# A change to a kernel

A Trainium2 kernel in Tile. Each change is traced through the code before it is run; then its result is given, and at the end why.

## The inputs

From the reference program:

~~~python
D_MODEL = 1024
BATCH = 1
SEQ = 512
DEPTH = 2
D_BRANCH = 512
D_MIX = 3 * D_BRANCH
A_HEADS = 4
A_QK_DIM = 64
A_V_DIM = 2 * A_QK_DIM
A_QK_COLS = A_HEADS * 2 * A_QK_DIM
A_V_COLS = A_HEADS * A_V_DIM
B_HEADS = 4
B_QK_DIM = 64
B_V_DIM = 128
B_QK_COLS = B_HEADS * B_QK_DIM
B_V_COLS = B_HEADS * B_V_DIM
RET_CHUNK = 128
ROPE_BASE = 10000.0
C_GROUPS = 4
C_GROUP_DIM = D_BRANCH // C_GROUPS
POOL_WINDOWS = (2, 4, 8, 16)
NUM_BUCKETS = 32
MAX_DISTANCE = 128
Q_BLOCK = 128
EPS = 1e-6
COLUMN_SIZES = (A_QK_COLS, A_QK_COLS, A_V_COLS, D_BRANCH,
                B_QK_COLS, B_QK_COLS, B_V_COLS, D_BRANCH,
                D_BRANCH, D_BRANCH)
D_IN = 2 * A_QK_COLS + A_V_COLS + 2 * B_QK_COLS + B_V_COLS + 4 * D_BRANCH
kernel_name = "hybrid_diffattn_retention_pool_encoder"
_drawn_inputs = setup_inputs
def setup_inputs(seed: int = 0) -> dict:
    key = jax.random.key(seed)
    ks = jax.random.split(key, 11)
    x = jax.random.normal(ks[0], (BATCH, SEQ, D_MODEL), jnp.float32)
    norm_w = 1.0 + 0.05 * jax.random.normal(ks[1], (DEPTH, D_MODEL), jnp.float32)
    w_in = jax.random.normal(ks[2], (DEPTH, D_MODEL, D_IN), jnp.float32) * D_MODEL ** -0.5
    diff_lambda = 0.1 * jax.random.normal(ks[3], (DEPTH, 4, A_QK_DIM), jnp.float32)
    diff_subln_w = 1.0 + 0.05 * jax.random.normal(ks[4], (DEPTH, A_V_DIM), jnp.float32)
    e = jnp.stack([5.0 + jnp.arange(B_HEADS, dtype=jnp.float32),
                   5.5 + jnp.arange(B_HEADS, dtype=jnp.float32)])
    ret_decay_logit = (jnp.log(jnp.power(2.0, e) - 1.0)[None]
                       + 0.05 * jax.random.normal(ks[5], (DEPTH, 2, B_HEADS), jnp.float32))
    pool_w = jax.random.normal(ks[6], (DEPTH, C_GROUPS, C_GROUP_DIM, C_GROUP_DIM), jnp.float32) * C_GROUP_DIM ** -0.5
    pool_scale = 0.5 + 0.1 * jax.random.normal(ks[7], (DEPTH, D_BRANCH), jnp.float32)
    w_out = jax.random.normal(ks[8], (DEPTH, D_MIX, D_MODEL), jnp.float32) * D_MIX ** -0.5
    rel_bias = 0.1 * jax.random.normal(ks[9], (NUM_BUCKETS, A_HEADS), jnp.float32)
    final_norm_w = 1.0 + 0.05 * jax.random.normal(ks[10], (D_MODEL,), jnp.float32)
    return {'x': x, 'norm_w': norm_w, 'w_in': w_in, 'diff_lambda': diff_lambda,
            'diff_subln_w': diff_subln_w, 'ret_decay_logit': ret_decay_logit,
            'pool_w': pool_w, 'pool_scale': pool_scale, 'w_out': w_out,
            'rel_bias': rel_bias, 'final_norm_w': final_norm_w}
def setup_inputs(seed=0):
    import zlib
    import numpy as np
    out = dict(_drawn_inputs(seed))
    spreads = {}
    factors = {'diff_lambda': 4.214, 'diff_subln_w': 3.336}
    for name, (base, spread) in spreads.items():
        noise = np.random.default_rng([zlib.crc32(name.encode()), seed]).standard_normal(out[name].shape)
        drawn = base * np.exp(spread * noise) if base else spread * noise
        out[name] = __import__('jax').numpy.asarray(drawn.astype(out[name].dtype))
    for name, factor in factors.items():
        out[name] = (out[name] * factor).astype(out[name].dtype)
    return out
~~~

## The kernel

This version passes the check below.

~~~python
import math
from contextlib import ExitStack
import numpy as np
import concourse.bass as bass
import concourse.tile as tile
from concourse import mybir
from concourse._compat import with_exitstack
F32 = mybir.dt.float32
F32R = mybir.dt.float32r
AF = mybir.ActivationFunctionType
ALU = mybir.AluOpType
AX = mybir.AxisListType
P = 128
S = 512
D = 1024
KD = D // P
NT = S // P
DEPTH = 2
EPS = 1e-6
WINDOWS = (2, 4, 8, 16)
AQ, AK, AV, AG, BQ, BK, BV, BG, CU, CG = 0, 512, 1024, 1536, 2048, 2304, 2560, 3072, 3584, 4096
WBUFS = 5
PADL = 8
START = "k0 k1 k2 x0 k3 x1 k4 x2 k5 x3 I k6 k7 R V"
UW = PADL + S + 8
HALF = (slice(0, 512), slice(512, 1024))
ORDERS = [
    "bv t0 t1 t2 bqk0 bg0 cu0 cg0 B0 bg1 B1 Cy0 bqk1 cu1 cg1 bg2 B2 Cy1 cu2 cg2 bg3 B3 Cy2 cu3 cg3 qk0 av ag0 qk1 ag1 A0 Cy3 oTU0 oTU1 Am0 qk2 ag2 A1 Am1 qk3 ag3 A2 Am2 A3 oRS0 oRS1 oP0 Am3 oQ0 oPQ1",
    "bv bqk0 bg0 cu0 cg0 B0 bg1 B1 Cy0 bqk1 cu1 cg1 bg2 B2 Cy1 cu2 cg2 bg3 B3 Cy2 cu3 cg3 qk0 av ag0 qk1 ag1 A0 Cy3 oTU0 oTU1 Am0 qk2 ag2 A1 Am1 qk3 ag3 A2 Am2 A3 oRS0 oRS1 oP0 Am3 oQ0 oPQ1",
]
ORDERS = [o.split() for o in ORDERS]
PAIRS = {"P": ("A", 0), "Q": ("A", 2), "R": ("B", 0), "S": ("B", 2), "T": ("C", 0), "U": ("C", 2)}
HIGH = {"A": 2000, "Am": 2000, "B": 300}
def _axes(text):
    out, group = [], None
    for w in text.replace("(", " ( ").replace(")", " ) ").split():
        if w == "(":
            group = []
        elif w == ")":
            out.append(group)
            group = None
        elif group is not None:
            group.append(w)
        else:
            out.append([w])
    return out
class View:
    def __init__(self, base, p0, p1, idx, steps):
        self.base, self.p0, self.p1, self.idx, self.steps = base, p0, p1, idx, steps
    def __getitem__(self, key):
        key = key if isinstance(key, tuple) else (key,)
        a, b, _ = key[0].indices(self.p1 - self.p0)
        return View(self.base, self.p0 + a, self.p0 + b, self.idx[key[1:]], self.steps + (("get", key),))
    def bitcast(self, dt):
        return View(self.base, self.p0, self.p1, self.idx, self.steps + (("bitcast", dt),))
    def rearrange(self, pattern, **sizes):
        if self.base.space == "dram":
            return View(self.base, self.p0, self.p1, self.idx, self.steps + (("rearrange", pattern, sizes),))
        lhs, rhs = (_axes(t) for t in pattern.split("->"))
        dims = {}
        for group, n in zip(lhs[1:], self.idx.shape):
            known = 1
            for g in group:
                known *= sizes.get(g, 1)
            for g in group:
                dims[g] = sizes.get(g, n // known)
        flat = [g for group in lhs[1:] for g in group]
        want = [g for group in rhs[1:] for g in group]
        idx = self.idx.reshape([dims[g] for g in flat]).transpose([flat.index(g) for g in want])
        idx = idx.reshape([math.prod(dims[g] for g in group) for group in rhs[1:]])
        return View(self.base, self.p0, self.p1, idx, self.steps + (("rearrange", pattern, sizes),))
    def partition_broadcast(self, n):
        return View(self.base, self.p0, self.p1, self.idx, self.steps + (("pbroadcast", n),))
    def window(self, row, first, pattern):
        return View(self.base, self.p0, self.p1, self.idx, self.steps + (("window", row, first, pattern),))
    def spread(self, n):
        return View(self.base, self.p0, self.p1, np.repeat(self.idx[..., None], n, -1), self.steps + (("spread", n),))
    def mask(self):
        if self.base.space == "dram":
            return 1
        m = np.zeros(self.base.free, np.uint8)
        m[self.idx.reshape(-1)] = 1
        return int.from_bytes(np.packbits(m).tobytes(), "big")
    def resolve(self):
        t = self.base.real
        for step in self.steps:
            if step[0] == "get":
                t = t[step[1]]
            elif step[0] == "bitcast":
                t = t.bitcast(step[1])
            elif step[0] == "rearrange":
                t = t.rearrange(step[1], **step[2])
            elif step[0] == "pbroadcast":
                t = t.partition_broadcast(step[1])
            elif step[0] == "spread":
                t = bass.AP(t.tensor, t.offset, [list(d) for d in t.ap] + [[0, step[1]]])
            else:
                t = bass.AP(t.tensor, t[step[1]:step[1] + 1, :].offset + step[2], step[3])
        return t
class Base:
    def __init__(self, space, tag, shape, bufs, dt):
        self.space, self.tag, self.shape, self.bufs, self.dt = space, tag, list(shape), bufs, dt
        self.free = math.prod(shape[1:])
        self.writes, self.reads, self.left, self.slot, self.real, self.chain = [], [], 0, None, None, None
        self.last = {}
class Op:
    __slots__ = ("engine", "method", "args", "kw", "deps", "users", "bases", "prio", "need", "ready", "end", "time",
                 "hold", "unit", "banks", "nb", "start", "inst")
LATENCY = {("PE", "PE"): 0, ("DVE", "DVE"): 127, ("ACT", "ACT"): 0, ("POOL", "POOL"): 60, ("SP", "SP"): 0,
           ("PE", "DVE"): 196, ("PE", "ACT"): 196, ("DVE", "PE"): 260, ("ACT", "PE"): 260, ("POOL", "DVE"): 60}
def latency(a, b):
    return LATENCY.get((a, b), 130)
class Recorder:
    def __init__(self):
        self.ops, self.boost, self.unit = [], 0, ""
        for name, engine in (("tensor", "PE"), ("vector", "DVE"), ("scalar", "ACT"), ("gpsimd", "POOL"), ("sync", "SP")):
            setattr(self, name, _Engine(self, name, engine))
    def tile(self, space, tag, shape, bufs, dt):
        b = Base(space, tag, shape, bufs, dt)
        return View(b, 0, shape[0], np.arange(b.free).reshape(shape[1:]), ())
    def add(self, name, engine, method, args, kw):
        op = Op()
        op.engine, op.method, op.args, op.kw = engine, (name, method), args, kw
        op.prio, op.unit = len(self.ops) - self.boost, self.unit
        outs = [args[0]] + ([kw["accum_out"]] if "accum_out" in kw else [])
        ins = [v for v in list(args[1:]) + [x for k, x in kw.items() if k != "accum_out"] if isinstance(v, View)]
        deps, bases = {}, []
        for views, write in ((ins, False), (outs, True)):
            for v in views:
                if not isinstance(v, View):
                    continue
                b, m = v.base, v.mask()
                if b not in bases:
                    bases.append(b)
                def hits(entries):
                    return [e for e in entries if e[1] < v.p1 and v.p0 < e[2] and e[3] & m]
                for e in hits(b.writes) + (hits(b.reads) if write else []):
                    if e[0] is not op:
                        deps[id(e[0])] = e[0]
                entry = (op, v.p0, v.p1, m)
                if write:
                    def covered(e):
                        return v.p0 <= e[1] and e[2] <= v.p1 and not e[3] & ~m and e[0] is not op
                    b.writes = [e for e in b.writes if not covered(e)] + [entry]
                    b.reads = [e for e in b.reads if not covered(e)]
                else:
                    b.reads.append(entry)
        if engine == "PE":
            b = outs[0].base
            if b.chain is not None:
                deps[id(b.chain)] = b.chain
            b.chain = op
        for b in bases:
            b.left += 1
        op.bases, op.deps, op.users = bases, list(deps.values()), []
        op.time, op.hold = cost(engine, method, args, kw)
        self.ops.append(op)
    def schedule(self):
        for op in self.ops:
            op.need, op.ready, op.end = len(op.deps), 0, None
            for d in op.deps:
                d.users.append(op)
        fifo, slots = {}, {}
        tile_ops = {}
        for op in self.ops:
            op.nb = len(op.bases)
            for b in op.bases:
                if id(b) not in tile_ops:
                    tile_ops[id(b)] = []
                    fifo.setdefault(b.tag, []).append((b, tile_ops[id(b)]))
                    slots.setdefault(b.tag, [(0, i, {}) for i in range(b.bufs)])
                tile_ops[id(b)].append(op)
        heads = {t: 0 for t in fifo}
        free = {e: 584 for e in ("PE", "DVE", "ACT", "POOL", "SP")}
        pools = {e: [] for e in free}
        bus, queue, order = 0, [], []
        def enable(op):
            if op.need == 0 and op.nb == 0:
                pools[op.engine].append(op)
        def grant(tag):
            q = fifo[tag]
            while heads[tag] < len(q) and slots[tag]:
                b, ops = q[heads[tag]]
                slots[tag].sort(key=lambda s: s[:2])
                _, b.slot, last = slots[tag].pop(0)
                heads[tag] += 1
                for op in ops:
                    for e, t in last.items():
                        op.ready = max(op.ready, t + latency(e, op.engine))
                    op.nb -= 1
                    enable(op)
        for tag in fifo:
            grant(tag)
        def ready(op):
            t = op.ready
            for b in op.banks:
                for e, end in b.last.items():
                    if e != op.engine:
                        t = max(t, end + latency(e, op.engine))
            return t
        for op in self.ops:
            op.banks = [b for b in op.bases if b.space == "psum"]
        while len(order) < len(self.ops):
            best = None
            for e, pl in pools.items():
                if pl:
                    t = max(free[e], min(ready(op) for op in pl))
                    if best is None or t < best[0]:
                        best = (t, e)
            assert best is not None, "the order of the units leaves every engine waiting"
            t, e = best
            pl = pools[e]
            op = min((o for o in pl if ready(o) <= t + SLACK[e]), key=lambda o: o.prio)
            pl.remove(op)
            start = max(t, ready(op))
            op.start = start
            free[e] = start + op.hold
            if e == "SP":
                bus = max(bus, start + 1100) + op.time
                op.end = bus + 908
                queue.append(op.end)
                if len(queue) >= QUEUE:
                    free[e] = max(free[e], queue[-QUEUE])
            else:
                op.end = start + op.time
            order.append(op)
            for b in op.bases:
                b.left -= 1
                b.last[e] = max(b.last.get(e, 0), op.end)
                if b.left == 0:
                    slots[b.tag].append((max(b.last.values()), b.slot, b.last))
                    grant(b.tag)
            for u in op.users:
                u.need -= 1
                u.ready = max(u.ready, op.end + latency(e, u.engine))
                enable(u)
        self.span = max(op.end for op in order)
        return order
class _Engine:
    def __init__(self, rec, name, engine):
        self._rec, self._name, self._engine = rec, name, engine
    def __getattr__(self, method):
        return lambda *args, **kw: self._rec.add(self._name, self._engine, method, args, kw)
QUEUE = 8
FINE = 2
SLACK = {"PE": 40, "DVE": 40, "ACT": 40, "POOL": 0, "SP": 0}
def cost(engine, method, args, kw):
    out = args[0]
    n = out.idx.size if isinstance(out, View) else 0
    psum = any(isinstance(a, View) and a.base.space == "psum" for a in args)
    if engine == "PE":
        if method == "transpose":
            return 109, 109
        f32 = args[1].base.dt == F32 and not any(s[0] == "bitcast" for s in args[1].steps)
        if f32:
            return 2 * 110 + 4 * n * 0.417, 2 * 110 + 4 * n * 0.417
        t = max(107, n * 0.417) + 2.5
        return t, t
    if engine == "SP":
        nbytes = (out.p1 - out.p0) * n * 4 if isinstance(out, View) and out.base.space != "dram" else P * D * 4
        if isinstance(out, View) and out.base.space == "dram":
            nbytes = 16384
        return nbytes / 360.0, 475
    if engine == "DVE":
        if method == "tensor_tensor":
            t = 1.041 * n + 69
        elif method == "scalar_tensor_tensor":
            t = 1.041 * n + (130 if isinstance(args[2], View) else 69)
        elif method == "tensor_scalar":
            t = (1.17 if psum else 0.64) * n + 69
        elif method == "tensor_copy":
            t = (1.04 if psum else 0.521) * n + 68
        elif method == "reciprocal":
            t = 6.2 * n + 69
        elif method == "memset":
            t = 9
        else:
            t = 1.041 * max(n, 2) + 75
        return t, t
    if engine == "ACT":
        t = 0.833 * n + (52 if psum else 94)
        for k in ("bias", "scale"):
            t += 93 * isinstance(kw.get(k), View)
        t += 93 * ("accum_out" in kw)
        return t, t
    if method == "tensor_tensor" and kw["op"] == ALU.pow:
        return 300 + 164 * n, 300 + 164 * n
    if method == "tensor_tensor":
        return 60 + 2.2 * n, 60 + 2.2 * n
    return 60 + 1.3 * n, 60 + 1.3 * n
def record(ins: dict, out: bass.AP):
    nc = Recorder()
    x_d = ins["x"][0]
    w_in, w_out = ins["w_in"], ins["w_out"]
    def sb(tag, shape, bufs=1, dt=F32, name=None):
        return nc.tile("sb", tag, shape, bufs, dt)
    def bank(tag, bufs):
        return nc.tile("psum", tag, [P, S], bufs, F32)
    def pj():
        return bank("pj", 3)
    def lgp():
        return bank("lg", 2)
    def tpp():
        return bank("tp", 2)
    def ovp():
        return bank("ov", 1)
    def soft():
        return sb("soft", [P, S], 4)
    def ttile(shape=(P, 1024), dt=F32):
        return sb("T", shape, 4, dt)
    def mixed(tag):
        return sb(tag, [P, 2, S], 4, F32R)
    xt = [[sb(f"x{t}{half}", [P, 512]) for half in range(2)] for t in range(NT)]
    def load_bcast(row):
        t = ttile()
        nc.sync.dma_start(t, row.partition_broadcast(P))
        return t
    def load_x(t):
        for half in range(2):
            nc.sync.dma_start(xt[t][half], x_d[t * P:(t + 1) * P, HALF[half]])
    neghalf = sb("neghalf", [P, 4])
    nc.vector.memset(neghalf, -0.5)
    nc.scalar.copy(sb("st", [P, 4], 4), neghalf)
    ident = sb("ident", [P, P])
    def g_cols(l, c):
        return [w_in[l, :, c:c + P].rearrange("(k p) c -> p k c", p=P)]
    def g_tok(l, c):
        return [w_in[l, g * 256:(g + 1) * 256, c:c + 512].rearrange("(k p) c -> p k c", p=P) for g in range(4)]
    def g_out(l, e0, half):
        return w_out[l, e0:e0 + 256, HALF[half]].rearrange("(k p) c -> p k c", p=P)
    def unit_granules(l, u):
        if u in ("bv", "av"):
            return g_tok(l, BV if u == "bv" else AV)
        kind, i = u[:-1], int(u[-1])
        if kind in ("bg", "ag", "cu", "cg"):
            return g_cols(l, {"bg": BG, "ag": AG, "cu": CU, "cg": CG}[kind] + i * P)
        if kind == "bqk":
            return g_cols(l, BQ + i * P) + g_cols(l, BK + i * P)
        if kind == "qk":
            return g_cols(l, AQ + i * P) + g_cols(l, AK + i * P)
        if kind[0] == "o":
            return [g_out(l, "PQRSTU".index(c) * 256, i) for c in kind[1:]]
        return []
    granules = [g for l in range(DEPTH) for u in ORDERS[l] for g in unit_granules(l, u)]
    wt = []
    wstate = [0]
    def emit_granule(parts=1):
        src = granules[len(wt)]
        shp = [P, src.shape[1], src.shape[2]]
        raw = sb("wraw", shp, 2)
        hi = sb("wh", shp, WBUFS, F32R)
        lo = sb("wl", shp, WBUFS, F32R)
        n = shp[1] // parts
        for i in range(parts):
            k = slice(i * n, (i + 1) * n)
            nc.sync.dma_start(raw[:, k, :], src[:, k, :])
            split(hi[:, k, :], lo[:, k, :], raw[:, k, :])
        wt.append((hi, lo))
    def take(n):
        i = wstate[0]
        wstate[0] += n
        while len(wt) < min(i + WBUFS, len(granules)):
            emit_granule()
        return wt[i:i + n]
    DUP = nc.vector
    def split(dh, dl, src):
        nc.scalar.copy(dh, src)
        nc.vector.tensor_tensor(dl, src, dh.bitcast(F32), op=ALU.subtract)
    stats = {}
    def square(t, half, junk):
        if half == 0:
            stats[t] = sb("st", [P, 4], 4)
        st = stats[t]
        nc.scalar.activation(junk, xt[t][half], AF.Square, scale=1.0 / math.sqrt(D), accum_out=st[:, half:half + 1])
        if half == 0:
            nc.vector.tensor_scalar(st[:, 0:1], st[:, 0:1], EPS, None, op0=ALU.add)
        else:
            nc.vector.tensor_scalar(st[:, 1:2], st[:, 1:2], st[:, 0:1], None, op0=ALU.add)
            nc.gpsimd.tensor_tensor(st[:, 2:3], st[:, 1:2], neghalf[:, 0:1], op=ALU.pow)
    def scaled(t, wb, dst, half):
        c = HALF[half]
        nc.vector.scalar_tensor_tensor(dst[:, c], xt[t][half], stats[t][:, 2:3], wb[:, c], op0=ALU.mult, op1=ALU.mult)
    def transpose4(src, step=None):
        tp = tpp()
        for j in range(4):
            blk = src[:, j::4] if step else src[:, j * P:(j + 1) * P]
            nc.tensor.transpose(tp[:, j * P:(j + 1) * P], blk, ident)
        return tp.rearrange("p (j c) -> p j c", j=4)
    def norm_tile(t, wb, hh, hl):
        xs = ttile()
        if t not in stats:
            square(t, 0, xs[:, HALF[0]])
        square(t, 1, xs[:, HALF[1]])
        for b in range(2):
            scaled(t, wb, xs, b)
        for b in range(2):
            tv = transpose4(xs[:, HALF[b]])
            split(hh[:, b * 4:b * 4 + 4, t * P:(t + 1) * P], hl[:, b * 4:b * 4 + 4, t * P:(t + 1) * P], tv)
    def mm3(ps, lh, ll, rh, rl, first, last):
        nc.tensor.matmul(ps, lh, rh, start=first, stop=False)
        nc.tensor.matmul(ps, lh, rl, start=False, stop=False)
        nc.tensor.matmul(ps, ll, rh, start=False, stop=last)
    def mm_stacked(ps, qk, m, cols):
        nc.tensor.matmul(ps, qk[:, m, cols], qk[:, 2 + 2 * m, :], start=True, stop=False)
        nc.tensor.matmul(ps, qk[:, m, cols], qk[:, 3 + 2 * m, :], start=False, stop=True)
    def proj_tok(ps, gs, hh, hl, t):
        for k in range(KD):
            wh, wl = gs[k // 2]
            mm3(ps, hh[:, k, t * P:(t + 1) * P], hl[:, k, t * P:(t + 1) * P],
                wh[:, k % 2, :], wl[:, k % 2, :], k == 0, k == KD - 1)
    def proj_T(hh, hl):
        (wh, wl), = take(1)
        ps = pj()
        for k in range(KD):
            mm3(ps, wh[:, k, :], wl[:, k, :], hh[:, k, :], hl[:, k, :], k == 0, k == KD - 1)
        return ps
    def stack_halves(dst, slots, src, scale, dup):
        for m in range(2):
            a, b = slice(64 * m, 64 * m + 64), slice(64 - 64 * m, P - 64 * m)
            s0 = slots + (2 * m if dup else m)
            hi = dst[a, s0, :]
            lo = dst[a, s0 + 1, :] if dup else dst[b, s0, :]
            if scale == 1.0:
                split(hi, lo, src[a, :])
            else:
                nc.scalar.activation(hi, src[a, :], AF.Copy, scale=scale)
                nc.vector.scalar_tensor_tensor(lo, src[a, :], scale, hi.bitcast(F32), op0=ALU.mult, op1=ALU.subtract)
            if dup:
                DUP.tensor_copy(dst[b, s0:s0 + 2, :], dst[a, s0:s0 + 2, :].bitcast(F32))
    def headnorm(ov, scale, g):
        o = sb("hn", [P, UW], 1)[:, 0:S]
        nc.scalar.copy(o, ov)
        og = sb("og", [P, S], 1)
        nc.vector.scalar_tensor_tensor(og, ov, scale, g, op0=ALU.mult, op1=ALU.mult)
        tv = transpose4(o, step=4)
        st = sb("st4", [P, 8], 2)
        for j in range(4):
            nc.scalar.activation(o[:, j * P:(j + 1) * P], tv[:, j, :], AF.Square, accum_out=st[:, j:j + 1])
        nc.vector.tensor_scalar(st[:, 0:4], st[:, 0:4], 1.0 / P, EPS, op0=ALU.mult, op1=ALU.add)
        nc.gpsimd.tensor_tensor(st[:, 4:8], st[:, 0:4], neghalf, op=ALU.pow)
        row = nc.tile("dram", "row", [S], 4, F32)
        nc.sync.dma_start(row.rearrange("(p j) -> p j", j=4), st[:, 4:8])
        rb = o
        nc.sync.dma_start(rb, row.partition_broadcast(P))
        nc.vector.tensor_tensor(og, og, rb, op=ALU.mult)
        return og
    def out_half(ms, half, after=None):
        ne = len(ms)
        gs = take(ne // 2)
        for t in range(NT):
            ps = pj()
            for e in range(ne):
                wh, wl = gs[e // 2]
                mm3(ps, ms[e][:, 0, t * P:(t + 1) * P], ms[e][:, 1, t * P:(t + 1) * P],
                    wh[:, e % 2, :], wl[:, e % 2, :], e == 0, e == ne - 1)
            xs = xt[t][half]
            nc.vector.tensor_tensor(xs, xs, ps, op=ALU.add)
            if after is not None:
                after(t)
    cols = sb("cols", [P, 16])
    lam_t = [cols[:, 10 + l:11 + l] for l in range(DEPTH)]
    gdram = nc.tile("dram", "gd", [4, 1024], 1, F32)
    ddram = nc.tile("dram", "dd", [8, 1024], 1, F32)
    edge = sb("edge", [P, 32])
    kdec = sb("kdec", [P, 32])
    def decay_tables():
        dec = soft()[0:8, 0:16]
        z = dec[:, 0:2]
        nc.sync.dma_start(z, ins["decay"])
        az = dec[:, 2:4]
        nc.vector.tensor_scalar(az, z, -1.0, None, op0=ALU.mult)
        nc.vector.tensor_tensor(az, az, z, op=ALU.max)
        y = dec[:, 4:6]
        nc.scalar.activation(y, az, AF.Exp, scale=-1.0)
        s = dec[:, 6:8]
        nc.vector.tensor_scalar(s, y, 2.0, None, op0=ALU.add)
        nc.vector.reciprocal(s, s)
        nc.vector.tensor_tensor(s, s, y, op=ALU.mult)
        s2 = dec[:, 8:10]
        nc.vector.tensor_tensor(s2, s, s, op=ALU.mult)
        acc = dec[:, 10:12]
        nc.vector.memset(acc, 1.0 / 21.0)
        for k in range(9, -1, -1):
            nc.vector.tensor_tensor(acc, acc, s2, op=ALU.mult)
            nc.vector.tensor_scalar(acc, acc, 1.0 / (2 * k + 1), None, op0=ALU.add)
        nc.vector.tensor_tensor(acc, acc, s, op=ALU.mult)
        lg = dec[:, 12:14]
        nc.vector.tensor_scalar(lg, z, 0.0, None, op0=ALU.min)
        nc.vector.scalar_tensor_tensor(lg, acc, -2.0, lg, op0=ALU.mult, op1=ALU.add)
        nb = dec[:, 14:15]
        nc.vector.tensor_scalar(nb, lg[:, 1:2], -1.0, None, op0=ALU.mult)
        dist = ttile()
        nc.sync.dma_start(dist[0:8, :], ins["c_dist"].partition_broadcast(8))
        arg = ttile()
        nc.vector.tensor_scalar(arg[0:8, :], dist[0:8, :], lg[:, 0:1], None, op0=ALU.mult)
        nc.vector.scalar_tensor_tensor(arg[0:8, :], dist[0:8, :], nb, arg[0:8, :], op0=ALU.mult, op1=ALU.min)
        nc.scalar.activation(arg[0:8, :], arg[0:8, :], AF.Exp)
        nc.sync.dma_start(ddram, arg[0:8, :])
        krow = soft()
        for i, first in enumerate((256, 384, 511, 639)):
            nc.sync.dma_start(krow[8 * i:8 * i + 8, 0:P], ddram[:, first:first + P])
        kt = tpp()
        nc.tensor.transpose(kt[:, 0:32], krow[0:32, 0:P], ident[0:32, 0:32])
        nc.vector.tensor_copy(kdec, kt[:, 0:32])
    def column_tables():
        nc.sync.dma_start(cols[:, 0:10], ins["scales"])
        for l in range(DEPTH):
            lam_init = 0.8 - 0.6 * math.exp(-0.3 * l)
            nc.vector.tensor_scalar(cols[:, l:l + 1], cols[:, l:l + 1], 0.5 * (1.0 - lam_init), None, op0=ALU.mult)
        nc.vector.tensor_scalar(cols[:, 2:10], cols[:, 2:10], 0.5, None, op0=ALU.mult)
        nc.sync.dma_start(edge[:, 0:26], ins["c_edge"].partition_broadcast(P))
    def bias_tables():
        oh, ohr = ttile(), ttile(dt=F32R)
        rb = soft()[0:32, 0:4]
        rbs = sb("rbs", [64, 4], 1, F32R)
        nc.sync.dma_start(rb, ins["rel_bias"])
        nc.sync.dma_start(oh[0:64, :], ins["c_onehot"])
        nc.scalar.copy(ohr[0:64, :], oh[0:64, :])
        split(rbs[0:32, :], rbs[32:64, :], rb)
        gsb = ttile()
        for i in range(2):
            ps = lgp()
            nc.tensor.matmul(ps[0:4, :], rbs, ohr[0:64, HALF[i]], start=True, stop=True)
            nc.vector.tensor_copy(gsb[0:4, HALF[i]], ps[0:4, :])
        nc.sync.dma_start(gdram, gsb[0:4, :])
        dl = soft()
        nc.sync.dma_start(dl, ins["diff_lambda"].rearrange("l a d -> (l a d)").partition_broadcast(P))
        dv = dl.rearrange("p (l a b d) -> p l a b d", l=2, a=2, b=2)
        pr = soft()[:, 0:256].rearrange("p (l a d) -> p l a d", l=2, a=2)
        nc.vector.tensor_tensor(pr, dv[:, :, :, 0, :], dv[:, :, :, 1, :], op=ALU.mult)
        ls = cols[:, 12:16]
        nc.vector.tensor_reduce(ls, pr.rearrange("p l a d -> p (l a) d"), axis=AX.X, op=ALU.add)
        nc.scalar.activation(ls, ls, AF.Exp)
        for l in range(DEPTH):
            lam_init = 0.8 - 0.6 * math.exp(-0.3 * l)
            nc.vector.tensor_tensor(lam_t[l], ls[:, 2 * l:2 * l + 1], ls[:, 2 * l + 1:2 * l + 2], op=ALU.subtract)
            nc.vector.tensor_scalar(lam_t[l], lam_t[l], lam_init, None, op0=ALU.add)
    def toeplitz(src, row):
        t = sb("wide", [P, 896], 1)
        nc.sync.dma_start(t, src.window(row, 0, [[1, P], [1, 896]]))
        return t
    def chunk_decay(row):
        t = sb("wide", [P, 896], 1)[:, 0:512].rearrange("p (j c) -> p j c", j=2)
        nc.sync.dma_start(t, ddram.window(row, 256, [[1, P], [P, 2], [1, 256]]))
        return t
    def toep_tile(t, i):
        return t[:, i * P:i * P + S][:, ::-1]
    class Layer:
        def __init__(self, l):
            self.l = l
            self.hh, self.hl = sb("hh", [P, KD, S], 1, F32R), sb("hl", [P, KD, S], 1, F32R)
            self.gates, self.qk, self.og = {}, {}, {}
            self.rb = self.rc = self.tables = None
            self.mix = {"A": {}, "B": {}, "C": {}}
        def norm(self, t, wb):
            norm_tile(t, wb, self.hh, self.hl)
        def values(self):
            self.vh, self.vl = sb("vh", [P, NT, 512], 1, F32R), sb("vl", [P, NT, 512], 1, F32R)
            gs = take(4)
            for t in range(NT):
                ps = pj()
                proj_tok(ps, gs, self.hh, self.hl, t)
                self.store_values(t, ps)
        def first_values(self):
            self.vh, self.vl = sb("vh", [P, NT, 512], 1, F32R), sb("vl", [P, NT, 512], 1, F32R)
            self.rb, self.rc = sb("rb", [P, S]), edge[:, 28:32]
            wcol = sb("st4", [P, 8], 2)
            nc.sync.dma_start(wcol, ins["norm_wT"][0])
            banks = [lgp(), lgp(), ovp(), pj()]
            for u in START.split():
                i = int(u[1:] or 0)
                if u[0] == "k":
                    raw = soft()
                    nc.sync.dma_start(raw, ins["xT"][i * P:(i + 1) * P, :])
                    w = wcol[:, i:i + 1]
                    nc.scalar.activation(self.hh[:, i, :], raw, AF.Copy, scale=w)
                    nc.vector.scalar_tensor_tensor(self.hl[:, i, :], raw, w, self.hh[:, i, :].bitcast(F32), op0=ALU.mult, op1=ALU.subtract)
                    if i % 2 == 0:
                        emit_granule(2 if i < FINE else 1)
                    wh, wl = wt[i // 2]
                    for t in range(NT):
                        ts = slice(t * P, (t + 1) * P)
                        mm3(banks[t], self.hh[:, i, ts], self.hl[:, i, ts], wh[:, i % 2, :], wl[:, i % 2, :], i == 0, i == KD - 1)
                elif u[0] == "x":
                    load_x(i)
                    for half in range(2):
                        square(i, half, soft())
                    nc.vector.tensor_copy(self.rc[:, i:i + 1], stats[i][:, 2:3])
                elif u[0] == "I":
                    nc.sync.dma_start(ident, ins["c_ident"])
                elif u[0] == "R":
                    row = nc.tile("dram", "row", [S], 4, F32)
                    nc.sync.dma_start(row.rearrange("(t p) -> p t", t=NT), self.rc)
                    nc.sync.dma_start(self.rb, row.partition_broadcast(P))
                else:
                    for t in range(NT):
                        self.store_values(t, banks[t])
            wstate[0] = 4
        def store_values(self, t, ps):
            hi, lo = self.vh[:, t, :], self.vl[:, t, :]
            if self.rc is None:
                split(hi, lo, ps)
            else:
                r = self.rc[:, t:t + 1]
                nc.scalar.activation(hi, ps, AF.Copy, scale=r)
                nc.vector.scalar_tensor_tensor(lo, ps, r, hi.bitcast(F32), op0=ALU.mult, op1=ALU.subtract)
        def scaled_T(self, ps, scale=1.0):
            if self.rb is None:
                return ps, scale
            t = soft()
            nc.vector.scalar_tensor_tensor(t, ps, scale, self.rb, op0=ALU.mult, op1=ALU.mult)
            return t, 1.0
        def to_mixed(self, branch, h, og):
            m = mixed("mB" if branch == "B" else "mAC")
            split(m[:, 0, :], m[:, 1, :], og)
            self.mix[branch][h] = m
        def gate(self, key):
            ps, _ = self.scaled_T(proj_T(self.hh, self.hl))
            g = sb("gate", [P, S], 2)
            nc.scalar.activation(g, ps, AF.Tanh, scale=0.5)
            nc.vector.scalar_tensor_tensor(g, g, 1.0, ps, op0=ALU.add, op1=ALU.mult)
            self.gates[key] = g
        def rotated(self):
            ps = proj_T(self.hh, self.hl)
            if self.tables is None:
                self.tables = [sb("cos", [P, S]), sb("sin", [P, S])]
                for t, name in zip(self.tables, ("c_cos", "c_sin")):
                    nc.sync.dma_start(t, ins[name])
                    if self.rb is not None:
                        nc.vector.tensor_tensor(t, t, self.rb, op=ALU.mult)
            cosT, sinT = self.tables
            sw = soft()
            for q in range(4):
                a, b = 32 * q, 32 * (q ^ 1)
                nc.scalar.copy(sw[a:a + 32, :], ps[b:b + 32, :])
            r = soft()
            nc.vector.tensor_tensor(r, ps, cosT, op=ALU.mult)
            nc.vector.tensor_tensor(sw, sw, sinT, op=ALU.mult)
            nc.vector.tensor_tensor(r, r, sw, op=ALU.add)
            return r
        def b_qk(self, pr):
            t = sb("qk", [P, 6, S], 2, F32R)
            row = 4 * self.l + 2 * pr
            r = self.rotated()
            stack_halves(t, 0, r, 1.0, False)
            qd = sb("qd", [P, S], 1)
            for hd in range(2):
                nc.sync.dma_start(qd[64 * hd:64 * hd + 64, :].rearrange("p (j c) -> p j c", j=2),
                                  ddram.window(row + hd, 255, [[0, 64], [257, 2], [1, 256]]))
            qr = soft()
            nc.vector.tensor_tensor(qr, r, qd[:, ::-1], op=ALU.mult)
            qx = sb("qx", [P, 2, S], 1, F32R)
            stack_halves(qx, 0, qr, 1.0, False)
            r = self.rotated()
            stack_halves(t, 2, r, 1.0, True)
            tv = transpose4(r)
            kr = soft()
            nc.vector.tensor_tensor(kr.rearrange("p (i g d) -> p i g d", i=4, g=2), tv.rearrange("p i (g d) -> p i g d", g=2),
                                    kdec.rearrange("p (i g) -> p i g", i=4)[:, :, row:row + 2].spread(64), op=ALU.mult)
            kd = ttile([P, 2, S], F32R)
            split(kd[:, 0, :], kd[:, 1, :], kr)
            st = lgp()
            for d in range(2):
                for i in range(2):
                    m = 2 * d + i
                    mm3(st[:, 256 * d:256 * d + 256], kd[:, 0, m * P:(m + 1) * P], kd[:, 1, m * P:(m + 1) * P],
                        self.vh[:, m, 256 * pr:256 * pr + 256], self.vl[:, m, 256 * pr:256 * pr + 256], i == 0, i == 1)
            sx = ttile([P, 8, P], F32R).rearrange("p (g x d) c -> p g x d c", g=2, x=2)
            sv = st.rearrange("p (d c) -> p d c", d=2)
            for hd in range(2):
                a, b = slice(64 * hd, 64 * hd + 64), slice(64 - 64 * hd, P - 64 * hd)
                src = sv[a, :, hd * P:(hd + 1) * P]
                nc.scalar.activation(sx[a, hd, 0, :, :], src, AF.Copy, scale=0.125)
                nc.vector.scalar_tensor_tensor(sx[a, hd, 1, :, :], src, 0.125, sx[a, hd, 0, :, :].bitcast(F32),
                                               op0=ALU.mult, op1=ALU.subtract)
                nc.vector.tensor_copy(sx[b, hd, :, :, :], sx[a, hd, :, :, :].bitcast(F32))
            self.qk["B", pr] = t, qx, sx
        def b_head(self, h):
            dt_ = chunk_decay(4 * self.l + h)
            qk, qx, sx = self.qk["B", h // 2]
            hd = h % 2
            ov = ovp()
            for ch in range(2):
                cs = slice(256 * ch, 256 * ch + 256)
                lg = lgp()
                for j in range(2):
                    ms = slice((2 * ch + j) * P, (2 * ch + j + 1) * P)
                    js = slice(256 * j, 256 * j + 256)
                    nc.tensor.matmul(lg[:, js], qk[:, 2 + 2 * hd, ms], qk[:, hd, cs], start=True, stop=False)
                    nc.tensor.matmul(lg[:, js], qk[:, 3 + 2 * hd, ms], qk[:, hd, cs], start=False, stop=True)
                s = soft()
                nc.vector.scalar_tensor_tensor(s.rearrange("p (j c) -> p j c", j=2), lg.rearrange("p (j c) -> p j c", j=2), 0.125,
                                               dt_[:, :, ::-1], op0=ALU.mult, op1=ALU.mult)
                it = ttile([P, 2, S], F32R)
                split(it[:, 0, :], it[:, 1, :], s)
                for j in range(2):
                    m, js = 2 * ch + j, slice(256 * j, 256 * j + 256)
                    mm3(ov[:, cs], self.vh[:, m, h * P:(h + 1) * P], self.vl[:, m, h * P:(h + 1) * P],
                        it[:, 0, js], it[:, 1, js], j == 0, False)
                for x in range(2):
                    nc.tensor.matmul(ov[:, cs], sx[:, hd, x, 1 - ch, :], qx[:, hd, cs], start=False, stop=x == 1)
            self.to_mixed("B", h, headnorm(ov, 0.5, self.gates["bg", h]))
        def a_qk(self, h):
            t = sb("qk", [P, 6, S], 2, F32R)
            stack_halves(t, 0, *self.scaled_T(proj_T(self.hh, self.hl), 0.125), False)
            stack_halves(t, 2, *self.scaled_T(proj_T(self.hh, self.hl)), True)
            self.qk["A", h] = t
        def a_head(self, h):
            qk = self.qk["A", h]
            bt = toeplitz(gdram, h)
            ov = ovp()
            for half in range(2):
                ah, al = ttile([P, NT, 256], F32R), ttile([P, NT, 256], F32R)
                for i2 in range(2):
                    i = half * 2 + i2
                    st = sb("sm", [P, 8], 4)
                    e = []
                    for mp in range(2):
                        lg = lgp()
                        mm_stacked(lg, qk, mp, slice(i * P, (i + 1) * P))
                        s = soft()
                        nc.vector.tensor_tensor_reduce(s, lg, toep_tile(bt, i), scale=1.0, scalar=-3e38,
                                                       op0=ALU.add, op1=ALU.max, accum_out=st[:, mp:mp + 1])
                        nc.vector.tensor_scalar(st[:, 2 + mp:3 + mp], st[:, mp:mp + 1], -1.0, None, op0=ALU.mult)
                        nc.scalar.activation(s, s, AF.Exp, bias=st[:, 2 + mp:3 + mp], accum_out=st[:, 4 + mp:5 + mp])
                        e.append(s)
                    nc.vector.reciprocal(st[:, 6:8], st[:, 4:6])
                    nc.vector.tensor_tensor(st[:, 7:8], st[:, 7:8], lam_t[self.l], op=ALU.mult)
                    nc.scalar.activation(e[1], e[1], AF.Copy, scale=st[:, 7:8])
                    nc.vector.scalar_tensor_tensor(e[0], e[0], st[:, 6:7], e[1], op0=ALU.mult, op1=ALU.subtract)
                    tv = transpose4(e[0])
                    split(ah[:, :, i2 * P:(i2 + 1) * P], al[:, :, i2 * P:(i2 + 1) * P], tv)
                for kt in range(NT):
                    mm3(ov[:, half * 256:(half + 1) * 256], self.vh[:, kt, h * P:(h + 1) * P],
                        self.vl[:, kt, h * P:(h + 1) * P], ah[:, kt, :], al[:, kt, :], kt == 0, kt == NT - 1)
            self.og[h] = headnorm(ov, cols[:, self.l:self.l + 1], self.gates["ag", h])
        def c_pool(self, gi):
            if gi == 0:
                pw = sb("wraw", [P, 8, P], 2)[:, 0:4, :]
                nc.sync.dma_start(pw, ins["pool_w"][self.l].rearrange("g c d -> c g d"))
                self.pwh, self.pwl = sb("pwh", [P, 4, P], 1, F32R), sb("pwl", [P, 4, P], 1, F32R)
                split(self.pwh, self.pwl, pw)
            w = WINDOWS[gi]
            hw = w // 2
            ps = proj_T(self.hh, self.hl)
            u = sb("u", [P, UW], 1)
            nc.gpsimd.memset(u[:, 0:PADL], 0.0)
            nc.gpsimd.memset(u[:, PADL + S:UW], 0.0)
            if self.rb is None:
                nc.scalar.copy(u[:, PADL:PADL + S], ps)
            else:
                nc.vector.tensor_tensor(u[:, PADL:PADL + S], ps, self.rb, op=ALU.mult)
            c = sb("hn", [P, UW], 1)
            n, step, cur = UW, 1, u
            while step < w:
                n -= step
                nc.vector.tensor_tensor(c[:, 0:n], cur[:, 0:n], cur[:, step:step + n], op=ALU.add)
                cur = c
                step *= 2
            ws = c[:, PADL - hw:PADL - hw + S]
            nc.vector.tensor_tensor(ws[:, 0:hw], ws[:, 0:hw], edge[:, 2 * hw - 2 - gi:3 * hw - 2 - gi], op=ALU.mult)
            if hw > 1:
                nc.vector.tensor_tensor(ws[:, S - hw + 1:S], ws[:, S - hw + 1:S], edge[:, 3 * hw - 2 - gi:4 * hw - 3 - gi], op=ALU.mult)
            nc.vector.scalar_tensor_tensor(ws, ws, 1.0 / w, u[:, PADL:PADL + S], op0=ALU.mult, op1=ALU.subtract)
            m = mixed("mAC")
            split(m[:, 0, :], m[:, 1, :], ws)
            self.mix["C"][gi] = m
        def c_mix(self, gi):
            m = self.mix["C"][gi]
            y = pj()
            mm3(y, self.pwh[:, gi, :], self.pwl[:, gi, :], m[:, 0, :], m[:, 1, :], True, True)
            cc = 2 + 4 * self.l + gi
            g = self.gates["cg", gi]
            nc.vector.scalar_tensor_tensor(g, y, cols[:, cc:cc + 1], g, op0=ALU.mult, op1=ALU.mult)
            split(m[:, 0, :], m[:, 1, :], g)
        def run(self, u, after):
            if u in ("bv", "av"):
                self.values()
                return
            kind, i = u[:-1], int(u[-1])
            if kind in ("bg", "ag", "cg"):
                self.gate((kind, i))
            elif kind == "bqk":
                self.b_qk(i)
            elif kind == "t":
                (decay_tables, column_tables, bias_tables)[i]()
            elif kind == "B":
                self.b_head(i)
            elif kind == "qk":
                self.a_qk(i)
            elif kind == "A":
                self.a_head(i)
            elif kind == "Am":
                self.to_mixed("A", i, self.og[i])
            elif kind == "cu":
                self.c_pool(i)
            elif kind == "Cy":
                self.c_mix(i)
            else:
                out_half([self.mix[PAIRS[c][0]][PAIRS[c][1] + e] for c in kind[1:] for e in range(2)], i, after)
    lay = Layer(0)
    lay.first_values()
    for l in range(DEPTH):
        nxt = None
        stats.clear()
        ORDER = ORDERS[l]
        half0 = max(n for n, u in enumerate(ORDER) if u[0] == "o" and u[-1] == "0")
        for n, u in enumerate(ORDER):
            if u == ORDER[-1]:
                if l + 1 < DEPTH:
                    nw = load_bcast(ins["norm_w"][l + 1])
                    nxt = Layer(l + 1)
                    def after(t):
                        nxt.norm(t, nw)
                else:
                    fw = load_bcast(ins["final_norm_w"])
                    yl = soft()
                    def after(t):
                        y = ttile()
                        square(t, 1, y[:, HALF[1]])
                        nc.boost = -40
                        for half in range(2):
                            c = HALF[half]
                            if t < NT - 1 if half == 0 else t < NT - 2:
                                scaled(t, fw, y, half)
                            elif half == 0:
                                nc.vector.tensor_tensor(yl, xt[t][0], fw[:, c], op=ALU.mult)
                                nc.vector.tensor_scalar(y[:, c], yl, stats[t][:, 2:3], None, op0=ALU.mult)
                            else:
                                yh = soft()
                                nc.gpsimd.tensor_tensor(yh, xt[t][1], fw[:, c], op=ALU.mult)
                                nc.scalar.activation(y[:, c], yh, AF.Copy, scale=stats[t][:, 2:3])
                            nc.sync.dma_start(out[0, t * P:(t + 1) * P, c], y[:, c])
                        nc.boost = 0
            elif n == half0:
                def after(t):
                    square(t, 0, soft())
            else:
                after = None
            nc.boost, nc.unit = HIGH.get("o" if u[0] == "o" else u[:-1], 0), u
            if l > 0 or n > 0:
                lay.run(u, after)
            nc.boost = 0
        lay = nxt
    return nc
@with_exitstack
def trunk(ctx: ExitStack, tc: tile.TileContext, ins: dict, out: bass.AP):
    pools = {
        "sb": ctx.enter_context(tc.tile_pool(name="sb", bufs=1)),
        "psum": ctx.enter_context(tc.tile_pool(name="ps", bufs=1, space=bass.MemoryType.PSUM)),
        "dram": ctx.enter_context(tc.tile_pool(name="dr", bufs=1, space=bass.MemoryType.DRAM)),
    }
    with tc.manual_schedule():
        for op in record(ins, out).schedule():
            for b in op.bases:
                if b.real is None:
                    name = f"{b.tag}_{b.slot}"
                    b.real = pools[b.space].tile(b.shape, b.dt, tag=name, bufs=1, name=name)
            def real(v):
                return v.resolve() if isinstance(v, View) else v
            name, method = op.method
            op.inst = getattr(getattr(tc.nc, name), method)(*[real(a) for a in op.args], **{k: real(v) for k, v in op.kw.items()})
def _constants():
    lin = np.linspace(0.0, 1.0, 32, dtype=np.float32)
    theta = np.float32(1.0) / (10000.0 ** lin.astype(np.float64)).astype(np.float32)
    ang = (theta[:, None] * np.arange(S, dtype=np.float32)[None, :]).astype(np.float64)
    cos = np.cos(ang).astype(np.float32)
    sin = np.sin(ang).astype(np.float32)
    rel = 511 - np.arange(1024)
    dist = rel.astype(np.float32)
    onehot = np.zeros((32, 1024), np.float32)
    for j, r in enumerate(rel):
        n = abs(int(r))
        b = n
        if n >= 8:
            b = 8
            while b < 15 and n * n >= 64 * 2 ** (b - 7):
                b += 1
        onehot[b + (16 if r > 0 else 0), j] = 1.0
    edge = np.ones(26, np.float32)
    for gi, w in enumerate(WINDOWS):
        hw = w // 2
        o = 2 * hw - 2 - gi
        for p in range(hw):
            edge[o + p] = w / (p + hw)
        for i, p in enumerate(range(S - hw + 1, S)):
            edge[o + hw + i] = w / (S - (p - hw))
    return {
        "c_ident": np.eye(P, dtype=np.float32),
        "c_cos": np.tile(cos, (4, 1)),
        "c_sin": np.tile(np.concatenate([-sin, sin]), (2, 1)),
        "c_dist": dist,
        "c_onehot": np.tile(onehot, (2, 1)),
        "c_edge": edge,
    }
def _arrays(inputs):
    plain = ("x", "norm_w", "w_in", "diff_lambda", "pool_w", "w_out", "rel_bias", "final_norm_w")
    a = {n: np.ascontiguousarray(inputs[n]) for n in plain}
    a["xT"] = np.ascontiguousarray(a["x"][0].T)
    a["norm_wT"] = np.ascontiguousarray(a["norm_w"].reshape(DEPTH, KD, P).transpose(0, 2, 1))
    a["scales"] = np.concatenate([np.asarray(inputs["diff_subln_w"]).T, np.asarray(inputs["pool_scale"]).reshape(8, P).T], axis=1)
    a["decay"] = np.ascontiguousarray(np.asarray(inputs["ret_decay_logit"]).transpose(0, 2, 1).reshape(8, 2))
    a.update(_constants())
    return a
def kernel(**inputs):
    import concourse.bacc as bacc
    from concourse.bass_utils import run_bass_kernel_spmd
    nc = bacc.Bacc("TRN2", target_bir_lowering=False, num_devices=1, dynamic_dma_scratch_size=1024)
    arrays, aps = {}, {}
    for name, a in _arrays(inputs).items():
        arrays[f"in_{name}"] = a
        aps[name] = nc.dram_tensor(f"in_{name}", a.shape, mybir.dt.from_np(a.dtype), kind="ExternalInput").ap()
    o = nc.dram_tensor("out_0", (1, S, D), F32, kind="ExternalOutput").ap()
    with tile.TileContext(nc) as tc:
        trunk(tc, aps, o)
    r = run_bass_kernel_spmd(nc, [arrays], core_ids=[0])
    return r.results[0]["out_0"]
~~~

## The check

Each version is built for the chip and then run in the instruction-level simulator with its race detector on. The run must end, and the outputs must be finite and agree with the reference within bounds. A version can fail by a data race, a semaphore race, a deadlock, NaN or inf, wrong values, a read of memory that it has not written, or a refusal by the build. The simulator fills memory that was never written with NaN and refuses most reads of bytes that still belong to an earlier tile. Tile gives a tile its slot at its first write; tiles of one tag take their slots in the order in which the code first writes them, while other ready work may be reordered; a deadlock over slots is found when the kernel is built. The race detector takes semaphore waits and drains, with what follows from them, as order. Queue order serves between TensorE's matmuls and transposes, except in the row-tile case below; on another engine it does not order a compute instruction's write after an earlier compute instruction's read, whatever the distance. It also counts as data races, when nothing orders them, two engines on one PSUM bank and 32-partition quadrant, reads included; two matmuls from different row tiles of one tiling mode into one bank and quadrant; and two Pool instructions in which different Q7 cores both read or both write the same 16 partitions, the cores being counted from each operand's start partition. A wait on an engine's compute instruction covers its earlier compute instructions. Most reads of SBUF or PSUM bytes last written under another tensor's name are refused, padding included.

## Change 1, to the kernel above

~~~diff
--- before.py
+++ after.py
@@ -353,8 +353,10 @@
         n = shp[1] // parts
         for i in range(parts):
             k = slice(i * n, (i + 1) * n)
+            was, nc.boost = nc.boost, HIGH.get("w", 0)
             nc.sync.dma_start(raw[:, k, :], src[:, k, :])
             split(hi[:, k, :], lo[:, k, :], raw[:, k, :])
+            nc.boost = was
         wt.append((hi, lo))
     def take(n):
         i = wstate[0]
@@ -375,8 +377,7 @@
         if half == 0:
             nc.vector.tensor_scalar(st[:, 0:1], st[:, 0:1], EPS, None, op0=ALU.add)
         else:
-            nc.vector.tensor_scalar(st[:, 1:2], st[:, 1:2], st[:, 0:1], None, op0=ALU.add)
-            nc.gpsimd.tensor_tensor(st[:, 2:3], st[:, 1:2], neghalf[:, 0:1], op=ALU.pow)
+            nc.gpsimd.tensor_scalar(st[:, 2:3], st[:, 1:2], st[:, 0:1], -0.5, op0=ALU.add, op1=ALU.pow)
     def scaled(t, wb, dst, half):
         c = HALF[half]
         nc.vector.scalar_tensor_tensor(dst[:, c], xt[t][half], stats[t][:, 2:3], wb[:, c], op0=ALU.mult, op1=ALU.mult)
@@ -436,8 +437,7 @@
         st = sb("st4", [P, 8], 2)
         for j in range(4):
             nc.scalar.activation(o[:, j * P:(j + 1) * P], tv[:, j, :], AF.Square, accum_out=st[:, j:j + 1])
-        nc.vector.tensor_scalar(st[:, 0:4], st[:, 0:4], 1.0 / P, EPS, op0=ALU.mult, op1=ALU.add)
-        nc.gpsimd.tensor_tensor(st[:, 4:8], st[:, 0:4], neghalf, op=ALU.pow)
+        nc.gpsimd.tensor_scalar(st[:, 4:8], st[:, 0:4], P * EPS, -0.5, op0=ALU.add, op1=ALU.pow)
         row = nc.tile("dram", "row", [S], 4, F32)
         nc.sync.dma_start(row.rearrange("(p j) -> p j", j=4), st[:, 4:8])
         rb = o
@@ -506,7 +506,7 @@
         nc.sync.dma_start(cols[:, 0:10], ins["scales"])
         for l in range(DEPTH):
             lam_init = 0.8 - 0.6 * math.exp(-0.3 * l)
-            nc.vector.tensor_scalar(cols[:, l:l + 1], cols[:, l:l + 1], 0.5 * (1.0 - lam_init), None, op0=ALU.mult)
+            nc.vector.tensor_scalar(cols[:, l:l + 1], cols[:, l:l + 1], 0.5 * math.sqrt(P) * (1.0 - lam_init), None, op0=ALU.mult)
         nc.vector.tensor_scalar(cols[:, 2:10], cols[:, 2:10], 0.5, None, op0=ALU.mult)
         nc.sync.dma_start(edge[:, 0:26], ins["c_edge"].partition_broadcast(P))
     def bias_tables():
@@ -699,7 +699,7 @@
                         it[:, 0, js], it[:, 1, js], j == 0, False)
                 for x in range(2):
                     nc.tensor.matmul(ov[:, cs], sx[:, hd, x, 1 - ch, :], qx[:, hd, cs], start=False, stop=x == 1)
-            self.to_mixed("B", h, headnorm(ov, 0.5, self.gates["bg", h]))
+            self.to_mixed("B", h, headnorm(ov, 0.5 * math.sqrt(P), self.gates["bg", h]))
         def a_qk(self, h):
             t = sb("qk", [P, 6, S], 2, F32R)
             stack_halves(t, 0, *self.scaled_T(proj_T(self.hh, self.hl), 0.125), False)
~~~

### Trace

1. The hunks, in the diff's order.
 - `emit_granule`: saves `nc.boost`, sets it to `HIGH.get("w", 0)` around the DMA and the `split`, and restores it. Tags "wraw", "wh", "wl"; no shape changes.
 - `square`, half 1: a DVE add and a Pool `tensor_tensor` pow become one Pool `tensor_scalar` on "st" columns 0, 1, 2.
 - `headnorm`: a DVE mult/add and a Pool pow become one Pool `tensor_scalar` from "st4" 0:4 to 4:8.
 - `column_tables`: `cols[:, l]` gains a factor sqrt(P).
 - `run` of B heads: the scale 0.5 becomes 0.5*sqrt(P).

2. Boost. `HIGH = {"A": 2000, "Am": 2000, "B": 300}` has no "w", so the value set is 0. What was it before? Granules come from `take` in `values`, `proj_T` and `out_half`, and from `first_values`. The units reaching them are av/bv, bg/ag/cg, cu, bqk, qk and o; each gets `HIGH.get(...)` = 0, and `first_values` runs with the initial 0. `a_head`, `b_head` and `to_mixed` never call `take`. The -40 in the final `after` encloses `scaled` and the stores, no granule. So 0 replaces 0 and this hunk changes no priority by its own value. `nc.boost` is an attribute, so the closure needs no `nonlocal`.

3. Operand order in `square`. The new call is `tensor_scalar(st[:, 2:3], st[:, 1:2], st[:, 0:1], -0.5, op0=ALU.add, op1=ALU.pow)`: out, input, scalar1, scalar2, as in the passing `(…, 1.0 / P, EPS, op0, op1)`. Result: (st1 + st0)^-0.5. Column 0 is the half-0 mean share plus EPS, from the kept line `st[:, 0:1], EPS, None, op0=ALU.add`; column 1 is the half-1 share. That is the old value. Column 1 no longer holds the sum; does anything read it? `scaled`, the `rc` copy and the final stores all use `stats[..][:, 2:3]`. Nobody does.

4. Legality on Pool. All operands are SBUF fp32, `[128,1]`, starting at partition 0; no PSUM is touched. Pool already ran `pow` in the passing code, as a tensor_tensor; here it is op1 of a tensor_scalar with one pointer scalar and one immediate. The Trainium skill's Vector engine page describes scalar operands as an immediate or a `[P, 1]` operand, but does not list Pool's ALU operations for this form. No printed line rules it out; this remains a residual doubt about the build.

5. Order in `square`. For t=0: ACT writes column 0, DVE rewrites it, ACT writes column 1, Pool reads 0 and 1. `add` collects the pointer scalar too, because `list(args[1:])` keeps every View, so both the DVE and the ACT writers become deps, and `b.left` counts the Pool op. The emitted order puts them first and Tile places the waits. Slot reuse: "st" has 4 buffers; the fifth tile is granted after the `b.left == 0` of an earlier one, and its ACT write must wait for the earlier readers through Tile. Pool's eight cores each serve their own partitions and every start partition is 0, so no Pool pair crosses cores.

6. `headnorm` numerics. The four ACT squares give the sum s over the 128 values of a head position. Old: (s/128 + EPS)^-0.5. New: (s + 128·EPS)^-0.5 = old / sqrt(128). The compensation belongs in `og`, made by `ov * scale * g` and then multiplied by `rb`. For B, scale is 0.5·sqrt(128), which cancels exactly up to rounding. For A, scale is `cols[:, self.l:self.l+1]`; columns 0 and 1 are each multiplied once in `for l in range(DEPTH)`. Is another column scaled by accident? The next line handles 2:10 separately, and `c_mix` reads `2 + 4*l + gi`, outside 0:2. `headnorm` has only these two callers. Both layers agree.

7. `headnorm` accesses. Pool reads 0:4, each column written by its `accum_out` for j=0..3, and writes 4:8 of the `[P, 8]` tile. The DMA then reads 4:8 after Pool. All bytes are written under this tile's name. The fp32 range is safe: s + 1.28e-4 is positive.

8. Unused remains. `neghalf` keeps its memset and its reader `nc.scalar.copy(sb("st", ...), neghalf)`, so its four columns are written before that read.

9. Deadlock? Two DVE instructions per site vanish and Pool costs fall to `60 + 1.3 * n`, so `schedule` may emit another order. Slots are granted per tag in record order and a ready op is never disabled, so whether all ops get issued does not depend on costs or priorities. The sequence of tile first uses is unchanged: every removed op acted on a tile already in use. The PSUM total stays 3+2+2+1 = 8 banks. The `best is not None` assert therefore stays satisfied.

10. Weighing. The algebra closes at all three scaling places, the boost hunk is inert, and dependencies are recorded for the new pointer scalar. The riskiest new access is Pool's read of `st[:, 0:1]` as a scalar, closed by `list(args[1:])` in `add` together with Tile's tracking. The one thing left is whether Pool accepts pow as op1 of `tensor_scalar`, which nothing contradicts. The forecast is a pass.

Verdict before the run: it passes the check (chance of passing: 90 in 100).

### Result

The version was refused by the build.

~~~text
AssertionError: tensor_scalar on nc.gpsimd: op0=add and op1=pow must each be one of bypass, add, subtract, mult, max, min, is_equal, is_gt, is_ge, is_le, is_lt, the Pool engine's TENSOR_SCALAR op set (neuron-cc: NCC_IXCG966 "Instruction engine check failed (Pool)"; a bit-vector op pair is a Vector-engine-only form there, NCC_IBIR766). not_equal and the bit-vector ops run on nc.vector.tensor_scalar; divide, pow, mod and abs_max on neither engine's tensor_scalar
  line 915, in kernel: trunk(tc, aps, o)
  line 862, in trunk: op.inst = getattr(getattr(tc.nc, name), method)(*[real(a) for a in op.args], **{k: real(v) for k, v in op.kw.items()})
~~~

## Trying a fix

The message refuses a `tensor_scalar` on `nc.gpsimd` with op0=add and op1=pow: `add` is in its listed Pool set, `pow` is not, and neither engine's `tensor_scalar` takes `pow`. Lines 862 and 915 are only the emission loop and its caller. The change wrote this pair twice, in `square` and in `headnorm`; the first emitted is likely `square`, which `first_values` calls. Step 4 left exactly this legality open. The repair needs the power in the form that Pool ran before, `tensor_tensor` against `neghalf`, with the addition as its own instruction. Moving the call to `nc.vector` would meet the same refusal. Keeping both additions on Pool preserves the removal of the vector instructions, and the sqrt(P) compensation stays at its places.

~~~diff
--- before.py
+++ after.py
@@ -378,5 +378,6 @@
             nc.vector.tensor_scalar(st[:, 0:1], st[:, 0:1], EPS, None, op0=ALU.add)
         else:
-            nc.gpsimd.tensor_scalar(st[:, 2:3], st[:, 1:2], st[:, 0:1], -0.5, op0=ALU.add, op1=ALU.pow)
+            nc.gpsimd.tensor_tensor(st[:, 1:2], st[:, 1:2], st[:, 0:1], op=ALU.add)
+            nc.gpsimd.tensor_tensor(st[:, 2:3], st[:, 1:2], neghalf[:, 0:1], op=ALU.pow)
     def scaled(t, wb, dst, half):
         c = HALF[half]
@@ -438,5 +439,6 @@
         for j in range(4):
             nc.scalar.activation(o[:, j * P:(j + 1) * P], tv[:, j, :], AF.Square, accum_out=st[:, j:j + 1])
-        nc.gpsimd.tensor_scalar(st[:, 4:8], st[:, 0:4], P * EPS, -0.5, op0=ALU.add, op1=ALU.pow)
+        nc.gpsimd.tensor_scalar(st[:, 0:4], st[:, 0:4], P * EPS, None, op0=ALU.add)
+        nc.gpsimd.tensor_tensor(st[:, 4:8], st[:, 0:4], neghalf, op=ALU.pow)
         row = nc.tile("dram", "row", [S], 4, F32)
         nc.sync.dma_start(row.rearrange("(p j) -> p j", j=4), st[:, 4:8])
~~~

No `tensor_scalar` carries `pow` any more; the remaining Pool one uses only the listed `add`. Each power reads what the preceding Pool addition wrote, on the same start partition 0, so every core reads its own partitions and Tile sees the dependency. `neghalf` is four columns wide, as both slices require. No tile or slot is added, and the algebra of the sqrt(P) factor is unchanged. A second fault hidden by the build refusal remains a small risk. Chance of passing: 91 in 100.

The patched version passed the check.

The run confirms that the build accepts the addition and the power as separate Pool instructions in both places, and that the values agree; the patched version was not run on a chip. The patch cures the fault for the check. It gives up the fusion, since each place now issues two Pool instructions. The additions could also have gone back to `nc.vector`. The boost hunk was not tested alone.

## Why change 1 failed

The deciding rule comes from the build's message: an operation is legal per instruction and engine, and a Pool `tensor_scalar` has a closed set that leaves the power out. Before the change, both powers were separate `tensor_tensor` instructions against `neghalf`, and the additions ran on DVE. `record` and `schedule` only build and order `Op` objects, so the assertion could fire only when `trunk` issued the real instruction.

On a chip. The build refuses this version, so no program exists and nothing reaches a chip.

The trace in hindsight. Step 4 went wrong. It argued "Pool already ran `pow` in the passing code, as a tensor_tensor" and added "No printed line rules it out"; it kept a residual doubt, but carried legality from one instruction to another with a different op set. Step 10 named the doubt, "whether Pool accepts pow as op1 of `tensor_scalar`", then dismissed it with "nothing contradicts".

The kernel before the change gave a hint: each power is a `tensor_tensor` against a `neghalf` tile that supplies -0.5, while the DVE line just before it in `headnorm` already fuses two ops in a `tensor_scalar`. `cost` likewise prices `pow` only under `tensor_tensor`. That is a hint, not the rule; the rule stands in the message.

Step 10 also ranked the Pool read of `st[:, 0:1]` as the riskiest access, which the message does not touch. Steps 3 and 6 hold on operand order and scaling, and the patched version computes the same values, though it writes the sum back into column 1. Step 9 miscounted with "Two DVE instructions per site vanish": each site loses one DVE instruction, and its Pool instruction is replaced by another, as step 1 says. Step 1 in turn places the changed B scale in `run`, while the line stands in `b_head`. Step 4 also describes only the call in `square` with "`[128,1]`" and "one pointer scalar and one immediate": the call in `headnorm` takes `[128, 4]` operands and two immediates. None of these slips bears on the refusal.

To carry over. When a change moves an ALU operation such as `pow` into another instruction or onto another engine, check the op set of that instruction on that engine; acceptance in the old place proves nothing.
